# A change to a kernel

A Trainium2 kernel in Tile for eight cores. Each change is traced through the code before it is run; then its result is given, and at the end why.

## The inputs

From the reference program:

~~~python
D_MODEL = 2048
BATCH = 1
SEQ = 256
DEPTH = 1
HEAD_DIM = 128
N_MIX_HEADS = D_MODEL // HEAD_DIM
N_HEADS_A = 4
N_HEADS_B = 6
N_HEADS_C = 6
DILATED_PATTERNS = ((128, 1), (512, 4), (2048, 16))
C_HEADS_PER_PATTERN = N_HEADS_C // len(DILATED_PATTERNS)
OUT_WIDTH = (N_HEADS_A + N_HEADS_B + C_HEADS_PER_PATTERN) * HEAD_DIM
MOBA_BLOCK = 256
MOBA_TOPK = 3
MOBA_Q_CHUNK = 64
SB_Q_BLOCK = 128
ROPE_THETA = 10000.0
MEM_LEN = 256
CROSS_HEADS = 4
CROSS_HEAD_DIM = 128
D_FF = 4 * D_MODEL
RMS_EPS = 1e-6
NEG_INF = -1e30
kernel_name = "hybrid_moba_stickbreak_dilated_block"
_drawn_inputs = setup_float32
def setup_float32(seed: int = 0) -> dict:
    key = jax.random.key(0)
    ks = jax.random.split(key, 17)
    f32 = jnp.float32
    def nrm(k, shape, scale):
        return jax.random.normal(k, shape, f32) * scale
    def gain(k, shape):
        return 1.0 + 0.02 * jax.random.normal(k, shape, f32)
    cw = CROSS_HEADS * CROSS_HEAD_DIM
    return {
        "x": nrm(ks[0], (BATCH, SEQ, D_MODEL), 1.0),
        "mem": nrm(ks[1], (BATCH, MEM_LEN, D_MODEL), 1.0),
        "g_mix": gain(ks[2], (DEPTH, D_MODEL)),
        "w_in": nrm(ks[3], (DEPTH, D_MODEL, 3 * N_MIX_HEADS * HEAD_DIM), D_MODEL ** -0.5),
        "g_out_a": gain(ks[4], (DEPTH, N_HEADS_A * HEAD_DIM)),
        "g_out_b": gain(ks[5], (DEPTH, N_HEADS_B * HEAD_DIM)),
        "g_out_c": gain(ks[6], (DEPTH, C_HEADS_PER_PATTERN * HEAD_DIM)),
        "w_out": nrm(ks[7], (DEPTH, OUT_WIDTH, D_MODEL), OUT_WIDTH ** -0.5),
        "g_cross": gain(ks[8], (DEPTH, D_MODEL)),
        "g_mem": gain(ks[9], (D_MODEL,)),
        "w_cq": nrm(ks[10], (DEPTH, D_MODEL, cw), D_MODEL ** -0.5),
        "w_ckv": nrm(ks[11], (DEPTH, D_MODEL, 2 * cw), D_MODEL ** -0.5),
        "w_co": nrm(ks[12], (DEPTH, cw, D_MODEL), cw ** -0.5),
        "g_mlp": gain(ks[13], (DEPTH, D_MODEL)),
        "w_up": nrm(ks[14], (DEPTH, D_MODEL, D_FF), D_MODEL ** -0.5),
        "w_down": nrm(ks[15], (DEPTH, D_FF, D_MODEL), D_FF ** -0.5),
        "g_final": gain(ks[16], (D_MODEL,)),
    }
def setup_float32(seed=0):
    import zlib
    import numpy as np
    out = dict(_drawn_inputs(seed))
    spreads = {}
    factors = {'g_out_a': 6.711,
     'g_out_b': 5.355,
     'g_out_c': 8.0,
     'g_cross': 8.0,
     'g_mem': 8.0,
     'g_mlp': 10.331,
     'g_final': 8.506}
    for name, (base, spread) in spreads.items():
        noise = np.random.default_rng([zlib.crc32(name.encode()), seed]).standard_normal(out[name].shape)
        drawn = base * np.exp(spread * noise) if base else spread * noise
        out[name] = __import__('jax').numpy.asarray(drawn.astype(out[name].dtype))
    for name, factor in factors.items():
        out[name] = (out[name] * factor).astype(out[name].dtype)
    return out
def setup_inputs():
    return {k: jnp.asarray(v).astype(jnp.bfloat16) for k, v in setup_float32(0).items()}
~~~

## The kernel

This version passes the check below.

~~~python
import numpy as np
import ml_dtypes
from concourse import mybir
import concourse.bass as bass
BF = mybir.dt.bfloat16
F32 = mybir.dt.float32
HF = mybir.dt.float16
U16 = mybir.dt.uint16
AF = mybir.ActivationFunctionType
ALU = mybir.AluOpType
AX = mybir.AxisListType
G8 = [list(range(8))]
ALLC = ("core_a", "core_b", "hbm")
NEG = -1.0e30
EPS = 1e-6
def input_shard_spec():
    return {
        "w_out": (None, None, ALLC),
        "w_cq": (None, ALLC, None),
        "w_ckv": (None, None, ("core_a", "core_b")),
        "mem": (None, "hbm", None),
        "w_co": (None, None, ALLC),
        "w_up": (None, None, ALLC),
        "w_down": (None, ALLC, None),
        "g_cross": (None, ALLC),
        "g_mlp": (None, ALLC),
        "g_final": (ALLC,),
    }
def _tables():
    inv = 1.0 / (10000.0 ** (np.arange(0, 128, 2, dtype=np.float64) / 128))
    ang = np.arange(256, dtype=np.float64)[None, :] * inv[:, None]
    cos = np.concatenate([np.cos(ang)] * 2, 0).astype(np.float32)
    sin = np.concatenate([np.sin(ang)] * 2, 0).astype(np.float32)
    trig = np.zeros((8, 128, 512), np.float32)
    flags = np.zeros((8, 128, 4), np.float32)
    tab = np.zeros((8, 128, 1024), np.float32)
    q = np.arange(256)[:, None]
    k = np.arange(256)[None, :]
    d = q - k
    for c in range(8):
        isA, isB, isC = c < 2, 2 <= c < 5, c >= 5
        if isB:
            trig[c, :, 0:256] = 1.0
            ok = d > 0
        else:
            trig[c, :, 0:256] = cos
            trig[c, :, 256:512] = sin
            ok = d >= 0
            if c == 5:
                ok = ok & (d <= 128)
            if c == 6:
                ok = ok & (d % 4 == 0)
            if c == 7:
                ok = ok & (d % 16 == 0)
        m = np.where(ok, 0.0, NEG).astype(np.float32)
        mt = m.T
        tab[c, :, 0:256] = mt[0:128, :]
        tab[c, :, 256:384] = mt[128:256, 128:256]
        tab[c, :, 384:512] = m[0:128, 0:128]
        tab[c, :, 512:768] = m[128:256, :]
        if isB:
            kk = np.arange(128)
            tab[c, :, 768:896] = -(kk[:, None] >= kk[None, :]).astype(np.float32)
            tab[c, :, 896:1024] = -1.0
        flags[c, :, 0] = float(not isB)
        flags[c, :, 1] = float(isA)
        flags[c, :, 2] = 1.0 - float(isA)
        flags[c, :, 3] = float(isC)
    sel = np.zeros((8, 128, 23), np.float32)
    for c in range(8):
        sel[c, :, 21] = float(c < 4)
        sel[c, :, 22] = float(c >= 4)
        sel[c, :, 20] = (1.0 / 512 if c < 2 else 1.0 / 768) ** 0.5
    for c in range(5):
        for h in range(2):
            sel[c, :, 10 * h + 2 * c + h] = 1.0
    ident = np.eye(128, dtype=np.float32)
    rot = np.zeros((128, 128), np.float32)
    for i in range(64):
        rot[i + 64, i] = -1.0
        rot[i, i + 64] = 1.0
    cst = np.concatenate([ident, rot], 1)
    return trig, np.concatenate([flags, sel], 2), tab, cst
def kernel(tc, ins, outs):
    nc = tc.nc
    V, S, P, T, Q = nc.vector, nc.scalar, nc.gpsimd, nc.tensor, nc.sync
    trig_np, flags_np, tab_np, cst_np = _tables()
    trig_d = nc.inline_tensor(trig_np.astype(np.float16), name="trig_d")
    flags_d = nc.inline_tensor(flags_np, name="flags_d")
    tab_d = nc.inline_tensor(tab_np.astype(ml_dtypes.bfloat16), name="tab_d")
    cst_d = nc.inline_tensor(cst_np.astype(ml_dtypes.bfloat16), name="cst_d")
    ENG = mybir.EngineType
    with tc.sbuf_pool(name="sb", bufs=1) as sb, tc.psum_pool(name="ps", bufs=1) as pp, \
            tc.manual_schedule(engines={ENG.PE, ENG.Activation, ENG.DVE, ENG.Pool, ENG.SP}):
        def st(name, shape, dt=BF, tag=None):
            return sb.tile(shape, dt, name=name, tag=tag or name)
        def acc(name, shape=(128, 512), dt=F32):
            return pp.tile(list(shape), dt, name=name, tag="acc", bufs=6)
        def tps(name, shape, dt=F32):
            return pp.tile(list(shape), dt, name=name, tag="tp", bufs=2)
        def after(load, trigger):
            tc.add_manual_dep(load.ins, trigger.ins.name,
                              mybir.DependencyInfo(mybir.DependencyClass.Sync, mybir.DependencyReason.DATA),
                              reason="load behind an exchange")
        gr = st("gr", [32, 128])
        S.dma_start(out=gr[0:16], in_=ins["g_mix"][0].rearrange("(c p) -> c p", p=128))
        cst = st("cst", [128, 256])
        S.dma_start(out=cst[:], in_=cst_d[:, :])
        S.preload_act_table_set("natural_log_exp_and_others")
        ident, rot = cst[:, 0:128], cst[:, 128:256]
        xs = st("xs", [128, 2, 2048])
        for t in range(2):
            for k in range(2):
                Q.dma_start(out=xs[:, t, k * 1024:(k + 1) * 1024],
                            in_=ins["x"][0, t * 128:(t + 1) * 128, k * 1024:(k + 1) * 1024])
        pid = Q.partition_id()
        w_in = ins["w_in"][0].rearrange("(c p) e -> p c e", p=128)
        wq, wk, wv = st("wq", [128, 16, 256]), st("wk", [128, 16, 256]), st("wv", [128, 16, 256])
        def load_win(w, off, order=(0, 1, 2, 3)):
            for i in order:
                Q.dma_start(out=w[:, 4 * i:4 * i + 4], in_=w_in[:, 4 * i:4 * i + 4, bass.ds(pid * 256 + off, 256)])
        load_win(wk, 2048, (0, 2, 1, 3))
        ms = st("ms", [128, 1, 2048])
        Q.dma_start(out=ms[:, 0], in_=ins["mem"][0])
        trig = st("trig", [128, 512], HF)
        Q.dma_start(out=trig[:], in_=trig_d.rearrange("c p f -> (c p) f")[bass.ds(pid * 128, 128), :])
        flags = st("flags", [128, 27], F32)
        Q.dma_start(out=flags[:], in_=flags_d.rearrange("c p f -> (c p) f")[bass.ds(pid * 128, 128), :])
        load_win(wq, 0)
        tab = st("tab", [128, 1024])
        Q.dma_start(out=tab[:], in_=tab_d.rearrange("c p f -> (c p) f")[bass.ds(pid * 128, 128), :])
        load_win(wv, 4096)
        wo = st("wo", [128, 12, 256])
        w_out = ins["w_out"][0].rearrange("(c p) e -> p c e", p=128)
        w_ckv = ins["w_ckv"][0].rearrange("(c p) e -> p c e", p=128)
        wkv = st("wkv", [128, 16, 256])
        for i in range(4):
            Q.dma_start(out=wkv[:, 4 * i:4 * i + 4], in_=w_ckv[:, 4 * i:4 * i + 4])
        xc = st("xc", [128, 2, 256])
        P.dma_start(out=gr[16:32], in_=ins["g_mem"].rearrange("(c p) -> c p", p=128))
        gr2 = st("gr2", [16, 128])
        P.dma_start(out=gr2[0:4], in_=ins["g_out_a"][0].rearrange("(c p) -> c p", p=128))
        P.dma_start(out=gr2[4:10], in_=ins["g_out_b"][0].rearrange("(c p) -> c p", p=128))
        P.dma_start(out=gr2[10:12], in_=ins["g_out_c"][0].rearrange("(c p) -> c p", p=128))
        P.dma_start(out=gr2[12:14], in_=ins["g_cross"][0].rearrange("(c p) -> c p", p=128))
        P.dma_start(out=gr2[14:16], in_=ins["g_mlp"][0].rearrange("(c p) -> c p", p=128))
        zero = st("zero", [128, 512])
        V.memset(zero[:], 0.0)
        wrm = tps("wrm", [128, 512])
        def warm(n):
            for _ in range(n):
                T.matmul(wrm[:], zero[:, 0:128], zero[:], start=True, stop=True)
        warm(10)
        cc1 = st("cc1", [128, 4], F32)
        V.memset(cc1[:, 0:1], EPS)
        V.memset(cc1[:, 1:2], 1.0)
        V.memset(cc1[:, 2:3], float(-0.5 * np.log(128.0)))
        epsc, onec, lsc = cc1[:, 0:1], cc1[:, 1:2], cc1[:, 2:3]
        ones = st("ones", [128, 128])
        V.memset(ones[:], 1.0)
        identh = st("identh", [128, 128], HF)
        def rstd(out, ss, n, bias=None):
            S.activation(out, ss, AF.Ln, bias=epsc, scale=1.0 / n)
            if bias is None:
                S.activation(out, out, AF.Exp, scale=-0.5)
            else:
                S.activation(out, out, AF.Exp, scale=-0.5, bias=bias)
        PCS = [(0, 0, 128), (0, 128, 128), (1, 0, 128), (1, 128, 96), (1, 224, 32)]
        XS = [4, 0, 0, 0, 0]
        E6 = [(0, 0, 256), (1, 0, 128), (1, 128, 96), (1, 224, 32)]
        ev0 = [st(f"ev0{t}", [128, 8, 2], F32) for t in range(2)]
        ev1 = [st(f"ev1{t}", [128, 8, 264], HF) for t in range(2)]
        ev2 = [st(f"ev2{t}", [128, 8, 66], HF) for t in range(2)]
        ev3 = [st(f"ev3{t}", [128, 8, 64], HF) for t in range(2)]
        ev4 = [st(f"ev4{t}", [128, 8, 256]) for t in range(2)]
        ev5 = [st(f"ev5{i}", [128, 8, n + XS[i]]) for i, (t, c0, n) in enumerate(PCS)]
        ev6 = [st(f"ev6{i}", [128, 8, n + (2 if c0 + n == 256 else 0)]) for i, (t, c0, n) in enumerate(E6)]
        ev7 = st("ev7", [128, 8, 128], HF)
        evs = (ev7, *ev0, *ev1, *ev2, *ev3, *ev4, *ev5, *ev6)
        with tc.collective(replica_groups=G8, shared_outs=[e[:] for e in evs], sems=len(evs)) as cc:
            sems = dict(zip([id(e) for e in evs], cc.sems))
            AG = "R p f -> S p R f"
            A2A = "R p S f -> S p R f"
            def xchg(dst, src, **kw):
                sem = sems[id(dst)]
                inc = cc.remote_dma_broadcast_einops(dst[:].bitcast(U16), src[:].bitcast(U16), remote_sem=sem, **kw)
                trig_ = cc.last_trigger
                cc.wait_inc(sem, inc, acquire=[dst[:]])
                return trig_
            gt = st("gt", [128, 48], F32)
            gmix, gmem, gout, gcr, gml = gt[:, 0:16], gt[:, 16:32], gt[:, 32:44], gt[:, 44:46], gt[:, 46:48]
            fS, fA, nfA, fC, fN, fH0, fH1 = (flags[:, i:i + 1] for i in (0, 1, 2, 3, 24, 25, 26))
            junk = st("junk", [128, 1024])
            junkv = st("junkv", [128, 1024])
            def turn_pe(src, t, dg, g):
                tp = acc("tpx", (128, 4, 128))
                for c in range(4):
                    c2 = g * 4 + c
                    T.matmul(tp[:, c], src[:, t, c2 * 128:(c2 + 1) * 128], dg[:], start=(c == 0), stop=True, skip_group_check=True)
                return tp
            def turn_out(tp, dst, gains, t, g, on_act):
                if gains is None:
                    o = dst[:, g * 4:g * 4 + 4, t * 128:(t + 1) * 128]
                    S.activation(o, tp[:], AF.Copy) if on_act else V.tensor_copy(o, tp[:])
                elif on_act:
                    for c in range(4):
                        S.activation(dst[:, g * 4 + c, t * 128:(t + 1) * 128], tp[:, c], AF.Copy, scale=gains[:, g * 4 + c:g * 4 + c + 1])
                else:
                    V.tensor_tensor(dst[:, g * 4:g * 4 + 4, t * 128:(t + 1) * 128], tp[:],
                                    gains[:, g * 4:g * 4 + 4].unsqueeze(2).to_broadcast([128, 4, 128]), ALU.mult)
            def sq_part(src, t, k, ssq):
                o = k * 1024
                S.activation(junk[:, 0:512], src[:, t, o:o + 512], AF.Square, accum_out=ssq[:, 4 * t + 2 * k:4 * t + 2 * k + 1])
                V.scalar_tensor_tensor(junkv[:, 0:512], src[:, t, o + 512:o + 1024], 1.0, src[:, t, o + 512:o + 1024], ALU.mult, ALU.mult,
                                       accum_out=ssq[:, 4 * t + 2 * k + 1:4 * t + 2 * k + 2])
            ssx = st("ssx", [128, 8], F32)
            rx = st("rx", [128, 2], F32)
            hT = st("hT", [128, 16, 256], HF)
            dgx = [st(f"dgx{t}", [128, 128], HF) for t in range(2)]
            sq_part(xs, 0, 0, ssx)
            sq_part(xs, 0, 1, ssx)
            V.tensor_reduce(rx[:, 0:1], ssx[:, 0:4], AX.X, ALU.add)
            rstd(rx[:, 0:1], rx[:, 0:1], 2048.0)
            gp = tps("gp", [128, 32], BF)
            T.transpose(gp[:], gr[:], ident[0:32, 0:32])
            V.tensor_copy(gt[:, 0:32], gp[:])
            sq_part(xs, 1, 0, ssx)
            V.tensor_scalar(dgx[0][:], ident, rx[:, 0:1], None, ALU.mult)
            tp0 = [turn_pe(xs, 0, dgx[0], g) for g in range(4)]
            sq_part(xs, 1, 1, ssx)
            V.tensor_reduce(rx[:, 1:2], ssx[:, 4:8], AX.X, ALU.add)
            rstd(rx[:, 1:2], rx[:, 1:2], 2048.0)
            V.tensor_copy(identh[:], ident)
            turn_out(tp0[0], hT, gmix, 0, 0, False)
            turn_out(tp0[1], hT, gmix, 0, 1, True)
            V.tensor_scalar(dgx[1][:], ident, rx[:, 1:2], None, ALU.mult)
            turn_out(tp0[2], hT, gmix, 0, 2, False)
            turn_out(tp0[3], hT, gmix, 0, 3, False)
            tp1 = [turn_pe(xs, 1, dgx[1], g) for g in range(4)]
            for g in range(4):
                turn_out(tp1[g], hT, gmix, 1, g, g in (1, 3))
            kps = {}
            def projk(t, cs):
                if 0 in cs:
                    kps[t] = acc(f"kps{t}", (128, 2, 128))
                for c in cs:
                    for h in range(2):
                        T.matmul(kps[t][:, h], wk[:, c, h * 128:(h + 1) * 128], hT[:, c, t * 128:(t + 1) * 128],
                                 start=(c == 0 and h == 0), stop=(c == 15), skip_group_check=True)
            projk(0, range(16))
            ssm = st("ssm", [128, 4], F32)
            rm = st("rm", [128, 1], F32)
            dgme = st("dgme", [128, 128], HF)
            sq_part(ms, 0, 0, ssm)
            sq_part(ms, 0, 1, ssm)
            V.tensor_reduce(rm[:], ssm[:], AX.X, ALU.add)
            rstd(rm[:], rm[:], 2048.0)
            def rope_mul(pt, nm, a, n, tt=None):
                if tt is None:
                    tt = []
                b = 256 * len(tt)
                tt.append(st(f"t{len(tt)}{nm}", [128, 2, n], HF))
                V.tensor_tensor(tt[-1][:], pt[:], trig[:, b + a:b + a + n].unsqueeze(1).to_broadcast([128, 2, n]), ALU.mult)
                return tt if len(tt) == 2 else rope_mul(pt, nm, a, n, tt)
            def rope_sum(tt, nm, n, scale):
                rp = tps(f"rp{nm}", [128, 2, n])
                T.matmul(rp[:], ident, tt[0][:], start=True, stop=False)
                T.matmul(rp[:], rot, tt[1][:], start=False, stop=True)
                r = st(f"{nm}r", [128, 2, n], HF)
                S.activation(r[:], rp[:], AF.Copy, scale=scale)
                return r
            memT = st("memT", [128, 16, 128], HF, tag="xs")
            qps = {}
            def projq(t, cs):
                if 0 in cs:
                    qps[t] = acc(f"qps{t}", (128, 2, 128))
                for c in cs:
                    for h in range(2):
                        T.matmul(qps[t][:, h], wq[:, c, h * 128:(h + 1) * 128], hT[:, c, t * 128:(t + 1) * 128],
                                 start=(c == 0 and h == 0), stop=(c == 15), skip_group_check=True)
            vps = {}
            vv = st("vv", [128, 2, 2, 128], HF)
            def projv(t, cs):
                if 0 in cs:
                    vps[t] = acc(f"vps{t}", (128, 2, 128))
                for c in cs:
                    T.matmul(vps[t][:], hT[:, c, t * 128:(t + 1) * 128], wv[:, c], start=(c == 0), stop=(c == 15))
            gsel, gown = st("gsel", [128, 2, 10], F32), st("gown", [128, 2], F32)
            def gains():
                gp1 = tps("gp1", [128, 16], BF)
                T.transpose(gp1[:], gr2[:], ident[0:16, 0:16])
                V.tensor_copy(gt[:, 32:48], gp1[:])
                V.tensor_tensor(gsel[:], flags[:, 4:24].rearrange("p (h j) -> p h j", h=2),
                                gout[:, 0:10].unsqueeze(1).to_broadcast([128, 2, 10]), ALU.mult)
                V.tensor_reduce(gown[:], gsel[:], AX.X, ALU.add)
                V.tensor_scalar(gown[:], gown[:], fC, None, ALU.add)
            projq(0, range(16))
            kt = rope_mul(kps[0], "k0", 0, 128)
            V.tensor_scalar(dgme[:], ident, rm[:], None, ALU.mult)
            kr = [rope_sum(kt, "k0", 128, 1.0), None]
            mtp = [turn_pe(ms, 0, dgme, g) for g in range(4)]
            qt0 = rope_mul(qps[0], "q0", 0, 128)
            qr = [rope_sum(qt0, "q0", 128, float(128 ** -0.5)), None]
            for g in range(2):
                turn_out(mtp[g], memT, gmem, 0, g, False)
            NB = [128, 256]
            maskT, maskQ = [tab[:, 0:128], tab[:, 128:384]], [tab[:, 384:512], tab[:, 512:768]]
            negU, negO = tab[:, 768:896], tab[:, 896:1024]
            mnb = [st(f"mnb{t}", [128, 2]) for t in range(2)]
            m4 = [st(f"m4{t}", [128, 2], F32) for t in range(2)]
            zc = [st(f"zc{t}", [128, 2, NB[t]], F32) for t in range(2)]
            sp = [st(f"sp{t}", [128, 2, NB[t]], HF) for t in range(2)]
            pT = [st(f"pT{t}", [128, 2, NB[t]], HF) for t in range(2)]
            dgm = [st(f"dgm{t}", [128, 2, 128]) for t in range(2)]
            cfac = [st(f"cfac{t}", [128, 2], F32) for t in range(2)]
            mmin = [st(f"mmin{t}", [128, 2], F32) for t in range(2)]
            sc = [st(f"sc{t}", [128, 2], F32) for t in range(2)]
            pe1 = [st(f"pe1{t}", [128, 264], HF) for t in range(2)]
            os_ = [st(f"os{t}", [128, 2, 128], HF) for t in range(2)]
            sT, sq, lp = [None, None], [None, None], [None, None]
            PS = {}
            def att_sT(t):
                n = NB[t]
                sT[t] = acc(f"sT{t}", (128, 2, n))
                T.matmul(sT[t][:], ident, maskT[t].unsqueeze(1).to_broadcast([128, 2, n]), start=True, stop=False, skip_group_check=True)
                for h in range(2):
                    for b in range(t + 1):
                        T.matmul(sT[t][:, h, b * 128:(b + 1) * 128], kr[b][:, h], qr[t][:, h], start=False,
                                 stop=(h == 1 and b == t), skip_group_check=True)
                V.tensor_scalar(zc[t][:], sT[t][:], 40.0, None, ALU.min)
            def att_se(t):
                S.activation(zc[t][:], zc[t][:], AF.Exp)
            def att_sl(t):
                S.activation(zc[t][:], zc[t][:], AF.Ln, bias=onec)
            def att_sq(t):
                n = NB[t]
                sq[t] = acc(f"sq{t}", (128, 2, n))
                T.matmul(sq[t][:], ident, maskQ[t].unsqueeze(1).to_broadcast([128, 2, n]), start=True, stop=False, skip_group_check=True)
                for h in range(2):
                    for b in range(t + 1):
                        T.matmul(sq[t][:, h, b * 128:(b + 1) * 128], qr[t][:, h], kr[b][:, h], start=False, stop=(h == 1 and b == t), skip_group_check=True)
                V.tensor_reduce(mnb[t][:], sq[t][:], AX.X, ALU.max, negate=True)
                pay = P.tensor_scalar(m4[t][:], mnb[t][:], fS, None, ALU.mult)
                xchg(ev0[t], m4[t], repeat=AG)
                P.tensor_tensor(dgm[t][:], ident.unsqueeze(1).to_broadcast([128, 2, 128]), m4[t][:].unsqueeze(2).to_broadcast([128, 2, 128]), ALU.mult)
                return pay
            def att_sp(t):
                V.scalar_tensor_tensor(sp[t][:], sT[t][:], 60000.0, zc[t][:], ALU.min, ALU.max)
            def att_p(t):
                for b in range(t + 1):
                    T.matmul(sT[t][:, :, b * 128:(b + 1) * 128], ones[:], dgm[t][:], start=False, stop=False, skip_group_check=True)
                T.matmul(sT[t][:], negU, sp[t][:], start=False, stop=(t == 0), skip_group_check=True)
                if t:
                    T.matmul(sT[t][:, :, 0:128], negO, sp[t][:, :, 128:256], start=False, stop=True, skip_group_check=True)
                S.activation(pT[t][:], sT[t][:], AF.Exp)
            def att_v(t):
                S.activation(vv[:, t], vps[t][:], AF.Copy)
            def att_o1(t):
                V.tensor_reduce(mmin[t][:], ev0[t][:, 5:8].rearrange("p r h -> p h r"), AX.X, ALU.min)
                V.tensor_tensor(mmin[t][:], mmin[t][:], m4[t][:], ALU.subtract)
                S.activation(cfac[t][:], mmin[t][:], AF.Exp, scale=fC)
            def att_o2(t):
                lp[t] = tps(f"lp{t}", [128, 2])
                for h in range(2):
                    for b in range(t + 1):
                        T.matmul(lp[t][:, h:h + 1], pT[t][:, h, b * 128:(b + 1) * 128], ones[:, 0:1], start=(h == 0 and b == 0), stop=(b == t), skip_group_check=True)
                o = PS["o", t] = acc(f"o{t}", (128, 2, 128))
                for h in range(2):
                    for b in range(t + 1):
                        T.matmul(o[:, h], pT[t][:, h, b * 128:(b + 1) * 128], vv[:, b, h], start=(h == 0 and b == 0), stop=(b == t), skip_group_check=True)
                pes = pe1[t][:, 256:264].bitcast(F32)
                V.tensor_scalar(sc[t][:], lp[t][:], fA, nfA, ALU.mult, ALU.add)
                V.reciprocal(sc[t][:], sc[t][:])
                V.tensor_tensor(sc[t][:], sc[t][:], cfac[t][:], ALU.mult)
                V.tensor_tensor(pes[:, 2:4], lp[t][:], cfac[t][:], ALU.mult)
            def att_o3(t):
                V.tensor_tensor(os_[t][:], PS["o", t][:], sc[t][:].unsqueeze(2).to_broadcast([128, 2, 128]), ALU.mult)
            def att_send(t):
                pes = pe1[t][:, 256:264].bitcast(F32)
                tp = tps("tpo", [128, 2, 128], HF)
                for h in range(2):
                    T.transpose(tp[:, h], os_[t][:, h], identh[:])
                for h in range(2):
                    S.activation(junk[:, 0:128], os_[t][:, h], AF.Square, scale=fN, accum_out=pes[:, h:h + 1])
                pay = V.tensor_tensor(pe1[t][:, 0:256].rearrange("p (h q) -> p h q", h=2), tp[:],
                                      gown[:].unsqueeze(2).to_broadcast([128, 2, 128]), ALU.mult)
                xchg(ev1[t], pe1[t], repeat=AG)
                return pay
            att_sT(0)
            att_se(0)
            att_sl(0)
            t00 = att_sq(0)
            for i in range(3):
                after(Q.dma_start(out=wo[:, 4 * i:4 * i + 4], in_=w_out[:, 4 * i:4 * i + 4]), t00)
            after(Q.dma_start(out=xc[:], in_=ins["x"][0].rearrange("(t p) d -> p t d", p=128)[:, :, bass.ds(pid * 256, 256)]), t00)
            gains()
            projv(0, range(0, 13))
            att_sp(0)
            att_o1(0)
            att_p(0)
            projv(0, range(13, 16))
            att_v(0)
            turn_out(mtp[2], memT, gmem, 0, 2, True)
            projk(1, range(0, 6))
            att_o2(0)
            att_o3(0)
            projk(1, range(6, 16))
            t10 = att_send(0)
            turn_out(mtp[3], memT, gmem, 0, 3, True)
            kt = rope_mul(kps[1], "k1", 128, 128)
            projq(1, range(0, 10))
            kr[1] = rope_sum(kt, "k1", 128, 1.0)
            projq(1, range(10, 16))
            qt1 = rope_mul(qps[1], "q1", 128, 128)
            wcq = st("wcq", [128, 2, 512])
            wco = st("wco", [128, 4, 256])
            wup = st("wup", [128, 16, 1024])
            w_up = ins["w_up"][0].rearrange("(c p) e -> p c e", p=128)
            def load_up(a, b, trigger):
                for c in range(a, b):
                    after(Q.dma_start(out=wup[:, c], in_=w_up[:, c]), trigger)
            def load_cq(trigger):
                after(Q.dma_start(out=wcq[:], in_=ins["w_cq"][0].rearrange("(c p) e -> p c e", p=128)), trigger)
            def load_co(trigger):
                after(Q.dma_start(out=wco[:], in_=ins["w_co"][0].rearrange("(c p) e -> p c e", p=128)), trigger)
            kc, vc, vT = st("kc", [128, 256], HF), st("vc", [128, 256], HF), st("vT", [128, 256], HF)
            pe7 = st("pe7", [128, 8, 128], HF)
            kvt = st("kvt", [128, 256], HF)
            def kvproj(cs):
                if 0 in cs:
                    PS["kv"] = acc("kvp", (128, 2, 128))
                kvp = PS["kv"]
                for c in cs:
                    for h in range(2):
                        T.matmul(kvp[:, h], wkv[:, c, h * 128:(h + 1) * 128], memT[:, c], start=(c == 0 and h == 0), stop=(c == 15), skip_group_check=True)
            def kvsend():
                pv = pe7[:].rearrange("p (a l b) t -> p a l b t", a=2, l=2)
                pay = None
                for h in range(2):
                    o, i_ = pv[:, :, h], PS["kv"][:, h].unsqueeze(1).unsqueeze(1).to_broadcast([128, 2, 2, 128])
                    pay = S.activation(o, i_, AF.Copy)
                xchg(ev7, pe7, rearrange=A2A)
                return pay
            def kvpick(v):
                a = 4 * v
                V.tensor_scalar(kvt[:], ev7[:, a:a + 2].rearrange("p r t -> p (r t)"), fH0, None, ALU.mult)
                V.scalar_tensor_tensor((vT if v else kc)[:], ev7[:, a + 2:a + 4].rearrange("p r t -> p (r t)"), fH1, kvt[:], ALU.mult, ALU.add)
            def vturn():
                vp = tps("vtp", [128, 2, 128], HF)
                for j in range(2):
                    T.transpose(vp[:, j], vT[:, j * 128:(j + 1) * 128], identh[:])
                S.activation(vc[:], vp[:].rearrange("p t d -> p (t d)"), AF.Copy)
            Lr = [st(f"Lr{t}", [128, 2], F32) for t in range(2)]
            tl = [st(f"tl{t}", [128, 2], F32) for t in range(2)]
            ss = [st(f"ss{t}", [128, 3], F32) for t in range(2)]
            p16 = [st(f"p16{t}", [128, 3, 256], HF) for t in range(2)]
            x1g = [st(f"x1g{t}", [128, 2, 128], HF) for t in range(2)]
            x1m = [st(f"x1m{t}", [128, 2, 128], F32) for t in range(2)]
            xsq = [st(f"xsq{t}", [128, 2, 128]) for t in range(2)]
            x2 = [st(f"x2{t}", [128, 256], F32) for t in range(2)]
            pe2 = [st(f"pe2{t}", [128, 8, 66], HF) for t in range(2)]
            for t in range(2):
                V.memset(pe2[t][64:128, :, 64:66], 0.0)
            def op1(t):
                e = ev1[t]
                es = e[:, :, 256:264].bitcast(F32)
                mt, msq = (st(f"{n}{t}", [128, 2, 128], HF) for n in ("mix", "msq"))
                mf = mt[:].rearrange("p h t -> p (h t)")
                V.tensor_tensor(mf, e[:, 5, 0:256], e[:, 6, 0:256], ALU.add)
                V.tensor_tensor(mf, mf, e[:, 7, 0:256], ALU.add)
                S.activation(msq[:], mt[:], AF.Square, scale=1.0 / 16)
                PS["mg", t], PS["msq", t] = mt, msq
            def op1b(t):
                es = ev1[t][:, :, 256:264].bitcast(F32)
                V.tensor_reduce(Lr[t][:], es[:, 5:8, 2:4].rearrange("p r s -> p s r"), AX.X, ALU.add)
                V.reciprocal(Lr[t][:], Lr[t][:])
                V.tensor_reduce(ss[t][:, 0:1], es[:, 0:2, 0:2], AX.XY, ALU.add)
                V.tensor_reduce(ss[t][:, 1:2], es[:, 2:5, 0:2], AX.XY, ALU.add)
                rstd(ss[t][:, 0:2], ss[t][:, 0:2], 1.0)
            def op2(t, Rs):
                e = ev1[t]
                if 0 in Rs:
                    PS["pAB", t] = [acc(f"pAB{t}{i}", (128, 256)) for i in range(2)]
                pAB = PS["pAB", t]
                for R in Rs:
                    for h in range(2):
                        T.matmul(pAB[int(R > 1)][:], e[:, R, h * 128:(h + 1) * 128], wo[:, 2 * R + h],
                                 start=(R in (0, 2) and h == 0), stop=(h == 1 and R in (1, 4)))
            def op3a(t):
                pC = PS["pC", t] = acc(f"pC{t}", (128, 2, 256))
                for h in range(2):
                    T.matmul(pC[:, h], PS["mg", t][:, h], woc[:, h], start=(h == 0), stop=True, skip_group_check=True)
            def op3b(t):
                csp = PS["cs", t] = tps("cs", [128, 2])
                for h in range(2):
                    T.matmul(csp[:, h:h + 1], PS["msq", t][:, h], ones[:, 0:1], start=(h == 0), stop=True, skip_group_check=True)
            pcs = [st(f"pcs{t}", [128, 256], HF) for t in range(2)]
            def op4(t):
                S.activation(pcs[t][:], PS["pC", t][:, 0], AF.Copy, scale=Lr[t][:, 0:1])
                V.tensor_tensor(tl[t][:], Lr[t][:], PS["cs", t][:], ALU.mult)
                V.scalar_tensor_tensor(tl[t][:], tl[t][:], 1.0, Lr[t][:], ALU.mult, ALU.mult, accum_out=ss[t][:, 2:3])
            def op5(t):
                rstd(ss[t][:, 2:3], ss[t][:, 2:3], 1.0)
                S.activation(p16[t][:, 0], PS["pAB", t][0][:], AF.Copy, scale=ss[t][:, 0:1])
                V.tensor_scalar(p16[t][:, 1], PS["pAB", t][1][:], ss[t][:, 1:2], None, ALU.mult)
                V.scalar_tensor_tensor(pcs[t][:], PS["pC", t][:, 1], Lr[t][:, 1:2], pcs[t][:], ALU.mult, ALU.add)
            def op6(t):
                V.tensor_scalar(p16[t][:, 2], pcs[t][:], ss[t][:, 2:3], None, ALU.mult)
            def x1a(t):
                x1T = PS["x1T", t] = acc(f"x1T{t}", (128, 2, 128))
                for i in (4, 0, 1, 2):
                    for j in range(2):
                        src = xc[:, t, j * 128:(j + 1) * 128] if i == 4 else p16[t][:, i, j * 128:(j + 1) * 128]
                        T.matmul(x1T[:, j], src, ident if i == 4 else identh[:], start=(i == 4 and j == 0), stop=(i == 2), skip_group_check=True)
                V.tensor_tensor(x1g[t][:], x1T[:], gcr.unsqueeze(2).to_broadcast([128, 2, 128]), ALU.mult)
            def x1s(t):
                S.activation(xsq[t][:], PS["x1T", t][:], AF.Square)
            def xsum(t):
                P.tensor_tensor(x2[t][:], xc[:, t], p16[t][:, 0], ALU.add)
                P.tensor_tensor(x2[t][:], x2[t][:], p16[t][:, 1], ALU.add)
                P.tensor_tensor(x2[t][:], x2[t][:], p16[t][:, 2], ALU.add)
            def x1b(t):
                qp = [acc(f"qp{t}{g}", (128, 2, 128)) for g in range(2)]
                for h in range(4):
                    for j in range(2):
                        T.matmul(qp[h // 2][:, h % 2], wcq[:, j, h * 128:(h + 1) * 128], x1g[t][:, j],
                                 start=(h % 2 == 0 and j == 0), stop=(j == 1), skip_group_check=True)
                s1p = tps("s1p", [64, 2])
                for u in range(2):
                    for j in range(2):
                        T.matmul(s1p[:, u:u + 1], xsq[t][:, j, u * 64:(u + 1) * 64], ones[:, 0:1], start=(u == 0 and j == 0), stop=(j == 1), skip_group_check=True)
                V.tensor_copy(pe2[t][:, 0:4, 0:64], qp[0][:].rearrange("p h (u q) -> p (h u) q", u=2))
                S.activation(pe2[t][:, 4:8, 0:64], qp[1][:].rearrange("p h (u q) -> p (h u) q", u=2), AF.Copy)
                pay = V.tensor_copy(pe2[t][0:64, :, 64:66].bitcast(F32).rearrange("p (h u) o -> p h (u o)", h=4),
                              s1p[:].unsqueeze(1).to_broadcast([64, 4, 2]))
                xchg(ev2[t], pe2[t], rearrange=A2A)
                return pay
            def x1c(t):
                V.tensor_tensor(x1m[t][:], PS["x1T", t][:], gml.unsqueeze(2).to_broadcast([128, 2, 128]), ALU.mult)
            r1 = [st(f"r1{t}", [64, 1], F32) for t in range(2)]
            nm = [st(f"nm{t}", [64, 1], F32) for t in range(2)]
            px = [st(f"px{t}", [64, 256], HF) for t in range(2)]
            lx = [st(f"lx{t}", [128, 64], F32) for t in range(2)]
            pxT = [st(f"pxT{t}", [128, 2, 64], HF) for t in range(2)]
            pe3 = [st(f"pe3{t}", [128, 64], HF) for t in range(2)]
            qc = [st(f"qc{t}", [128, 64], HF) for t in range(2)]
            def cr0(t):
                e = ev2[t]
                qs = tps("qs", [128, 64])
                for R in range(8):
                    T.matmul(qs[:], identh[:], e[:, R, 0:64], start=(R == 0), stop=(R == 7))
                V.tensor_copy(qc[t][:], qs[:])
            def cr1(t):
                e = ev2[t]
                sx = acc(f"sx{t}", (64, 256))
                T.matmul(sx[:], qc[t][:], kc[:], start=True, stop=True)
                V.tensor_reduce(r1[t][:], e[0:64, :, 64:66].bitcast(F32).rearrange("p r o -> p (r o)"), AX.X, ALU.add)
                S.activation(r1[t][:], r1[t][:], AF.Ln, bias=epsc[0:64], scale=1.0 / 2048)
                S.activation(r1[t][:], r1[t][:], AF.Exp, scale=-0.5, bias=lsc[0:64])
                V.reduce_max(nm[t][:], sx[:], axis=AX.X, negate=True)
                V.tensor_tensor(nm[t][:], nm[t][:], r1[t][:], ALU.mult)
                S.activation(px[t][:], sx[:], AF.Exp, bias=nm[t][:], scale=r1[t][:])
            def cr2(t):
                ptp = tps("ptp", [128, 2, 64], HF)
                for j in range(2):
                    T.transpose(ptp[:, j], px[t][:, j * 128:(j + 1) * 128], identh[0:64, 0:64])
                PS["ptp", t] = ptp
            def cr3a(t):
                V.tensor_copy(pxT[t][:], PS["ptp", t][:])
            def cr3(t):
                lb = tps("lb", [128, 64])
                for j in range(2):
                    T.matmul(lb[:], ones[:], pxT[t][:, j], start=(j == 0), stop=(j == 1))
                ox = tps("ox", [128, 64])
                for j in range(2):
                    T.matmul(ox[:], vc[:, j * 128:(j + 1) * 128], pxT[t][:, j], start=(j == 0), stop=(j == 1))
                V.reciprocal(lx[t][:], lb[:])
                pay = V.tensor_tensor(pe3[t][:], ox[:], lx[t][:], ALU.mult)
                xchg(ev3[t], pe3[t], repeat=AG)
                return pay
            def co(t):
                oT = ev3[t][:].rearrange("p (h u) q -> p h (u q)", h=4)
                x2p = [acc(f"x2p{t}{j}", (128, 128)) for j in range(2)]
                pe4 = st(f"pe4{t}", [128, 256])
                for j in range(2):
                    for h in range(4):
                        T.matmul(x2p[j][:], wco[:, h, j * 128:(j + 1) * 128], oT[:, h], start=(h == 0), stop=(h == 3))
                    pay = V.scalar_tensor_tensor(pe4[:, j * 128:(j + 1) * 128], x2p[j][:], gml[:, j:j + 1], x1m[t][:, j], ALU.mult, ALU.add)
                xchg(ev4[t], pe4, repeat=AG)
                return pay
            ss2 = st("ss2", [128, 2], F32)
            def resid(t):
                oT = ev3[t][:].rearrange("p (h u) q -> p h (u q)", h=4)
                x2q = acc(f"x2q{t}", (128, 256))
                for h in range(4):
                    T.matmul(x2q[:], oT[:, h], wco[:, h], start=(h == 0), stop=(h == 3))
                V.tensor_tensor(x2[t][:], x2[t][:], x2q[:], ALU.add)
                S.activation(junk[:, 0:256], x2[t][:], AF.Square, accum_out=ss2[:, t:t + 1])
            w_dn = ins["w_down"][0].rearrange("(c p) e -> p c e", p=128)
            wdn = []
            gfin = st("gfin", [128, 256])
            def load_down(a, b, gate=None):
                for k in range(a, b):
                    i = k // 2
                    if k % 2 == 0:
                        wdt[i] = st(f"wdn{i}", [128, 2, 2048], tag=("wk", "wq", "wv", "ms")[i])
                    ld = Q.dma_start(out=wdt[i][:, k % 2], in_=w_dn[:, k])
                    if gate is not None:
                        after(ld, gate)
                    wdn.append(wdt[i][:, k % 2])
            wdt = {}
            up = {}
            u2 = [st(f"u2{t}", [128, 8, 128]) for t in range(2)]
            def mlp_up(t, cs):
                if 0 in cs:
                    up[t] = [acc(f"up{t}{b}", (128, 4, 128)) for b in range(2)]
                for c in cs:
                    for f in range(8):
                        T.matmul(up[t][f // 4][:, f % 4], wup[:, c, f * 128:(f + 1) * 128], ev4[t][:, c // 2, (c % 2) * 128:(c % 2) * 128 + 128],
                                 start=(c == 0 and f % 4 == 0), stop=(c == 15), skip_group_check=True)
            def mlp_act(t):
                for b in range(2):
                    ur = st(f"ur{b}", [128, 4, 128], F32)
                    S.activation(ur[:], up[t][b][:], AF.Relu)
                    V.tensor_tensor(u2[t][:, 4 * b:4 * b + 4], ur[:], ur[:], ALU.mult)
            woc = st("woc", [128, 2, 256], HF)
            P.tensor_tensor(woc[:], wo[:, 10:12], gout[:, 10:12].unsqueeze(2).to_broadcast([128, 2, 256]), ALU.mult)
            load_cq(t10)
            load_up(0, 2, t10)
            kvproj(range(0, 6))
            qr[1] = rope_sum(qt1, "q1", 128, float(128 ** -0.5))
            kvproj(range(6, 9))
            att_sT(1)
            att_se(1)
            op2(0, range(0, 2))
            op1(0)
            att_sl(1)
            op1b(0)
            t01 = att_sq(1)
            load_up(2, 4, t01)
            op3a(0)
            op2(0, range(2, 3))
            op3b(0)
            op2(0, range(3, 5))
            op4(0)
            op5(0)
            op6(0)
            att_sp(1)
            kvproj(range(9, 16))
            t7 = kvsend()
            att_p(1)
            x1a(0)
            x1s(0)
            att_o1(1)
            projv(1, range(0, 4))
            t20 = x1b(0)
            projv(1, range(4, 16))
            att_v(1)
            kvpick(0)
            att_o2(1)
            cr0(0)
            att_o3(1)
            t11 = att_send(1)
            load_up(4, 5, t20)
            load_co(t11)
            load_up(5, 7, t11)
            cr1(0)
            kvpick(1)
            vturn()
            xsum(0)
            x1c(0)
            op2(1, range(0, 2))
            cr2(0)
            op1(1)
            cr3a(0)
            op1b(1)
            op2(1, range(2, 3))
            t30 = cr3(0)
            load_up(7, 9, t30)
            op3a(1)
            op3b(1)
            op2(1, range(3, 5))
            op4(1)
            op5(1)
            op6(1)
            t40 = co(0)
            x1a(1)
            x1s(1)
            t21 = x1b(1)
            xsum(1)
            x1c(1)
            resid(0)
            load_up(9, 15, t21)
            mlp_up(0, range(0, 1))
            cr0(1)
            mlp_up(0, range(1, 2))
            cr1(1)
            mlp_up(0, range(2, 5))
            cr2(1)
            cr3a(1)
            mlp_up(0, range(5, 6))
            load_up(15, 16, t21)
            t31 = cr3(1)
            load_down(0, 1, t31)
            mlp_up(0, range(6, 9))
            t41 = co(1)
            load_down(1, 8, t41)
            Q.dma_start(out=gfin[:], in_=ins["g_final"][:].partition_broadcast(128))
            mlp_up(0, range(9, 12))
            resid(1)
            mlp_up(0, range(12, 16))
            mlp_act(0)
            mlp_up(1, range(0, 16))
            mlp_act(1)
            r2s = st("r2s", [128, 2], F32)
            x3 = st("x3", [128, 2, 256], F32)
            pe5 = [st(f"pe5{i}", [128, 8, n + XS[i]]) for i, (t, c0, n) in enumerate(PCS)]
            pe6 = [st(f"pe6{i}", [128, n + (2 if c0 + n == 256 else 0)]) for i, (t, c0, n) in enumerate(E6)]
            s3 = st("s3", [128, 2, 5], F32)
            V.memset(s3[:], 0.0)
            V.tensor_copy(pe5[0][:, :, 128:132].bitcast(F32), ss2[:].unsqueeze(1).to_broadcast([128, 8, 2]))
            rf = st("rf", [128, 2], F32)
            ot = [st(f"ot{t}", [128, 8, 256], tag=("hT", "xs")[t]) for t in range(2)]
            yps = {}
            def down(i, fs=range(8)):
                t, c0, n = PCS[i]
                if 0 in fs:
                    yps[i] = [acc(f"yp{i}{g}", (128, 4, n)) for g in range(2)]
                for f in fs:
                    wr = wdn[f].rearrange("p (S e) -> p S e", S=8)[:, :, c0:c0 + n]
                    for g in range(2):
                        T.matmul(yps[i][g][:], u2[t][:, f], wr[:, g * 4:(g + 1) * 4], start=(f == 0), stop=(f == 7))
                if 7 in fs:
                    V.tensor_copy(pe5[i][:, 0:4, 0:n], yps[i][0][:])
                    S.activation(pe5[i][:, 4:8, 0:n], yps[i][1][:], AF.Copy)
                    xchg(ev5[i], pe5[i], rearrange=A2A)
            def gather(i):
                t, c0, n = PCS[i]
                ysum = tps(f"ysum{i}", [128, n])
                e = ev5[i]
                for R in range(8):
                    T.matmul(ysum[:], ident, e[:, R, 0:n], start=(R == 0), stop=(R == 7))
                if i == 0:
                    V.tensor_reduce(r2s[:], e[:, :, n:n + 4].bitcast(F32).rearrange("p r o -> p o r"), AX.X, ALU.add)
                    V.tensor_scalar(r2s[:], r2s[:], 1.0 / 2048, EPS, ALU.mult, ALU.add)
                    V.reciprocal(r2s[:], r2s[:])
                sl = slice(c0, c0 + n)
                V.scalar_tensor_tensor(x3[:, t, sl], ysum[:], r2s[:, t:t + 1], x2[t][:, sl], ALU.mult, ALU.add)
                S.activation(junk[:, 0:n], x3[:, t, sl], AF.Square, accum_out=s3[:, t, i:i + 1])
                k = [k for k, (t_, a, m) in enumerate(E6) if t_ == t and a <= c0 < a + m][0]
                a, m = E6[k][1:]
                pay = V.tensor_tensor(pe6[k][:, c0 - a:c0 - a + n], x3[:, t, sl], gfin[:, sl], ALU.mult)
                if c0 + n == 256:
                    V.tensor_reduce(pe6[k][:, m:m + 2].bitcast(F32), s3[:, t], AX.X, ALU.add)
                if c0 + n == a + m:
                    xchg(ev6[k], pe6[k], repeat=AG)
                return pay
            def finish(t, trigger=None):
                es = [(e, c0, n) for e, (t_, c0, n) in zip(ev6, E6) if t_ == t]
                e, c0, n = es[-1]
                V.tensor_reduce(rf[:, t:t + 1], e[:, :, n:n + 2].bitcast(F32).rearrange("p r o -> p (r o)"), AX.X, ALU.add)
                rstd(rf[:, t:t + 1], rf[:, t:t + 1], 2048.0)
                hs = (0, 8) if t == 0 else (0, 4, 8)
                for a, b in zip(hs, hs[1:]):
                    m = (a + 3 * b) // 4
                    for e, c0, n in es:
                        V.tensor_scalar(ot[t][:, a:m, c0:c0 + n], e[:, a:m, 0:n], rf[:, t:t + 1], None, ALU.mult)
                        S.activation(ot[t][:, m:b, c0:c0 + n], e[:, m:b, 0:n], AF.Copy, scale=rf[:, t:t + 1])
                    if t:
                        store(t, a, b)
            def store(t, a, b):
                return Q.dma_start(out=outs[0][0, t * 128:(t + 1) * 128, a * 256:b * 256], in_=ot[t][:, a:b].rearrange("p r e -> p (r e)"))
            down(0)
            down(1)
            gather(0)
            down(2, range(0, 4))
            gather(1)
            down(2, range(4, 8))
            finish(0)
            down(3)
            gather(2)
            down(4)
            gather(3)
            tr6 = gather(4)
            after(store(0, 0, 8), tr6)
            finish(1)
~~~

## The check

Each version is built for the chip and then run in the instruction-level simulator with its race detector on. The run must end, and the outputs must be finite and agree with the reference within bounds. A version can fail by a data race, a semaphore race, a deadlock, NaN or inf, wrong values, a read of memory that it has not written, or a refusal by the build. The simulator fills memory that was never written with NaN and refuses most reads of bytes that still belong to an earlier tile. Tile gives a tile its slot at its first write; tiles of one tag take their slots in the order in which the code first writes them, while other ready work may be reordered; a deadlock over slots is found when the kernel is built. The race detector takes semaphore waits and drains, with what follows from them, as order. Queue order serves between TensorE's matmuls and transposes, except in the row-tile case below; on another engine it does not order a compute instruction's write after an earlier compute instruction's read, whatever the distance. It also counts as data races, when nothing orders them, two engines on one PSUM bank and 32-partition quadrant, reads included; two matmuls from different row tiles of one tiling mode into one bank and quadrant; and two Pool instructions in which different Q7 cores both read or both write the same 16 partitions, the cores being counted from each operand's start partition. A wait on an engine's compute instruction covers its earlier compute instructions. Most reads of SBUF or PSUM bytes last written under another tensor's name are refused, padding included.

## Change 1, to the kernel above

~~~diff
--- before.py
+++ after.py
@@ -134,8 +134,6 @@
         w_out = ins["w_out"][0].rearrange("(c p) e -> p c e", p=128)
         w_ckv = ins["w_ckv"][0].rearrange("(c p) e -> p c e", p=128)
         wkv = st("wkv", [128, 16, 256])
-        for i in range(4):
-            Q.dma_start(out=wkv[:, 4 * i:4 * i + 4], in_=w_ckv[:, 4 * i:4 * i + 4])
         xc = st("xc", [128, 2, 256])
         P.dma_start(out=gr[16:32], in_=ins["g_mem"].rearrange("(c p) -> c p", p=128))
         gr2 = st("gr2", [16, 128])
@@ -224,9 +222,11 @@
             gp = tps("gp", [128, 32], BF)
             T.transpose(gp[:], gr[:], ident[0:32, 0:32])
             V.tensor_copy(gt[:, 0:32], gp[:])
+            warm(3)
             sq_part(xs, 1, 0, ssx)
             V.tensor_scalar(dgx[0][:], ident, rx[:, 0:1], None, ALU.mult)
             tp0 = [turn_pe(xs, 0, dgx[0], g) for g in range(4)]
+            warm(3)
             sq_part(xs, 1, 1, ssx)
             V.tensor_reduce(rx[:, 1:2], ssx[:, 4:8], AX.X, ALU.add)
             rstd(rx[:, 1:2], rx[:, 1:2], 2048.0)
@@ -339,8 +339,8 @@
                 for h in range(2):
                     for b in range(t + 1):
                         T.matmul(sq[t][:, h, b * 128:(b + 1) * 128], qr[t][:, h], kr[b][:, h], start=False, stop=(h == 1 and b == t), skip_group_check=True)
-                V.tensor_reduce(mnb[t][:], sq[t][:], AX.X, ALU.max, negate=True)
-                pay = P.tensor_scalar(m4[t][:], mnb[t][:], fS, None, ALU.mult)
+                pay = V.tensor_reduce(mnb[t][:], sq[t][:], AX.X, ALU.max, negate=True)
+                P.tensor_scalar(m4[t][:], mnb[t][:], fS, None, ALU.mult)
                 xchg(ev0[t], m4[t], repeat=AG)
                 P.tensor_tensor(dgm[t][:], ident.unsqueeze(1).to_broadcast([128, 2, 128]), m4[t][:].unsqueeze(2).to_broadcast([128, 2, 128]), ALU.mult)
                 return pay
@@ -390,21 +390,23 @@
             att_se(0)
             att_sl(0)
             t00 = att_sq(0)
-            for i in range(3):
+            for i in range(4):
+                after(Q.dma_start(out=wkv[:, 4 * i:4 * i + 4], in_=w_ckv[:, 4 * i:4 * i + 4]), t00)
+            for i in range(1):
                 after(Q.dma_start(out=wo[:, 4 * i:4 * i + 4], in_=w_out[:, 4 * i:4 * i + 4]), t00)
             after(Q.dma_start(out=xc[:], in_=ins["x"][0].rearrange("(t p) d -> p t d", p=128)[:, :, bass.ds(pid * 256, 256)]), t00)
             gains()
             projv(0, range(0, 13))
             att_sp(0)
+            att_p(0)
             att_o1(0)
-            att_p(0)
             projv(0, range(13, 16))
             att_v(0)
-            turn_out(mtp[2], memT, gmem, 0, 2, True)
-            projk(1, range(0, 6))
+            projk(1, range(0, 4))
             att_o2(0)
             att_o3(0)
-            projk(1, range(6, 16))
+            turn_out(mtp[2], memT, gmem, 0, 2, True)
+            projk(1, range(4, 16))
             t10 = att_send(0)
             turn_out(mtp[3], memT, gmem, 0, 3, True)
             kt = rope_mul(kps[1], "k1", 128, 128)
@@ -550,13 +552,13 @@
                 for R in range(8):
                     T.matmul(qs[:], identh[:], e[:, R, 0:64], start=(R == 0), stop=(R == 7))
                 V.tensor_copy(qc[t][:], qs[:])
+                V.tensor_reduce(r1[t][:], e[0:64, :, 64:66].bitcast(F32).rearrange("p r o -> p (r o)"), AX.X, ALU.add)
+                S.activation(r1[t][:], r1[t][:], AF.Ln, bias=epsc[0:64], scale=1.0 / 2048)
+                S.activation(r1[t][:], r1[t][:], AF.Exp, scale=-0.5, bias=lsc[0:64])
             def cr1(t):
                 e = ev2[t]
                 sx = acc(f"sx{t}", (64, 256))
                 T.matmul(sx[:], qc[t][:], kc[:], start=True, stop=True)
-                V.tensor_reduce(r1[t][:], e[0:64, :, 64:66].bitcast(F32).rearrange("p r o -> p (r o)"), AX.X, ALU.add)
-                S.activation(r1[t][:], r1[t][:], AF.Ln, bias=epsc[0:64], scale=1.0 / 2048)
-                S.activation(r1[t][:], r1[t][:], AF.Exp, scale=-0.5, bias=lsc[0:64])
                 V.reduce_max(nm[t][:], sx[:], axis=AX.X, negate=True)
                 V.tensor_tensor(nm[t][:], nm[t][:], r1[t][:], ALU.mult)
                 S.activation(px[t][:], sx[:], AF.Exp, bias=nm[t][:], scale=r1[t][:])
@@ -625,46 +627,48 @@
                     V.tensor_tensor(u2[t][:, 4 * b:4 * b + 4], ur[:], ur[:], ALU.mult)
             woc = st("woc", [128, 2, 256], HF)
             P.tensor_tensor(woc[:], wo[:, 10:12], gout[:, 10:12].unsqueeze(2).to_broadcast([128, 2, 256]), ALU.mult)
+            for i in range(1, 3):
+                after(Q.dma_start(out=wo[:, 4 * i:4 * i + 4], in_=w_out[:, 4 * i:4 * i + 4]), t10)
+            after(Q.dma_start(out=xc[:], in_=ins["x"][0].rearrange("(t p) d -> p t d", p=128)[:, :, bass.ds(pid * 256, 256)]), t10)
             load_cq(t10)
-            load_up(0, 2, t10)
-            kvproj(range(0, 6))
+            op2(0, range(0, 2))
             qr[1] = rope_sum(qt1, "q1", 128, float(128 ** -0.5))
-            kvproj(range(6, 9))
+            op1(0)
+            op1b(0)
+            op2(0, range(2, 3))
+            op3a(0)
+            op3b(0)
             att_sT(1)
             att_se(1)
-            op2(0, range(0, 2))
-            op1(0)
-            att_sl(1)
-            op1b(0)
-            t01 = att_sq(1)
-            load_up(2, 4, t01)
-            op3a(0)
-            op2(0, range(2, 3))
-            op3b(0)
             op2(0, range(3, 5))
             op4(0)
             op5(0)
+            att_sl(1)
             op6(0)
+            t01 = att_sq(1)
+            load_up(0, 2, t01)
             att_sp(1)
-            kvproj(range(9, 16))
-            t7 = kvsend()
-            att_p(1)
+            kvproj(range(0, 8))
             x1a(0)
             x1s(0)
+            kvproj(range(8, 14))
+            t20 = x1b(0)
+            load_up(2, 4, t20)
+            kvproj(range(14, 16))
+            t7 = kvsend()
             att_o1(1)
-            projv(1, range(0, 4))
-            t20 = x1b(0)
-            projv(1, range(4, 16))
+            att_p(1)
+            projv(1, range(0, 6))
+            cr0(0)
+            projv(1, range(6, 16))
             att_v(1)
+            att_o2(1)
             kvpick(0)
-            att_o2(1)
-            cr0(0)
+            cr1(0)
             att_o3(1)
             t11 = att_send(1)
-            load_up(4, 5, t20)
             load_co(t11)
-            load_up(5, 7, t11)
-            cr1(0)
+            load_up(4, 7, t11)
             kvpick(1)
             vturn()
             xsum(0)
~~~

### Trace

1. Hunks in order.
 - The four early `wkv` loads go.
 - `warm(3)` is added twice: matmuls into `wrm` (tag "tp").
 - `att_sq` returns the DVE `tensor_reduce` instead of the Pool `tensor_scalar`; this becomes `t00` and `t01`.
 - After `att_sq(0)`: four `wkv` loads are gated on `t00`, and the `wo` loop shrinks to `range(1)`. `att_o1(0)` moves behind `att_p(0)`, and `turn_out(mtp[2]...)` moves behind `att_o3(0)`.
 - The `r1` statistics move from `cr1` to `cr0`.
 - After the `woc` line: `wo` loads for `range(1, 3)` and a second `xc` load, both gated on `t10`.
 - The middle schedule of `op*`, `kvproj`, `att_*(1)` and `x1*(0)` is reordered; "acc" has 6 slots and "tp" has 2.

2. Early `wkv` removal. The readers are `kvproj`, `wkv[:, c, h * 128:(h + 1) * 128]`. The first call is now `kvproj(range(0, 8))`, after `att_sp(1)`. The new loads write `wkv[:, 4 * i:4 * i + 4]` for i = 0, 1, 2, 3, so chunks 0..15 are all written right behind `att_sq(0)`, before any reader in code order. Tracked dependencies make the matmuls wait.

3. `warm(3)` twice. Does `wrm` still hold its slot? "tp" is first written in the order `wrm`, `gp`, then `rpk0`, `rpq0`. Two slots hold `wrm` and `gp`. Both added calls stand before `rope_sum(kt, "k0", ...)`, so `rpk0` takes whichever slot is released first, and neither release depends on `rpk0`. `zero` was set by the memset. Output is 512 fp32, one bank. Closed.

4. `pay = V.tensor_reduce(...)`. It is used only as the trigger in `after`. The gated loads touch `wkv`, `wo`, `xc` and `wup`, none of which the reduce feeds. `m4[t]` is still written by `P.tensor_scalar` before `xchg(ev0[t], m4[t], ...)`. Only the timing of loads moves.

5. `att_p(0)` ahead of `att_o1(0)`. `att_p` reads `dgm[0]`, `sp[0]` and `ones`: `dgm` was written by Pool in `att_sq(0)`, `sp` by `att_sp(0)` just before. `att_o1` writes `cfac[0]`, read first in `att_o2(0)`, which is still later. `turn_out(mtp[2])` on ScalarE now follows `att_o3(0)` and precedes every `kvproj`, so `memT` chunks 8..11 are written in time.

6. Does holding `mtp[2]` longer exhaust "acc"? Live tiles:
 - At `sT0`: `mtp[2]`, `mtp[3]`, `sT0` = 3; with `sq0`, 4; with `vps0`, 5.
 - `att_p(0)` frees `sT0`, `att_v(0)` frees `vps0`, and the reduce frees `sq0`.
 - At `kps1`: `mtp[2]`, `mtp[3]`, `kps1` = 3; with `o0`, 4. Even with late frees, each reader stands earlier on its own queue and waits for nothing later on PE.
No cycle here.

7. Statistics in `cr0`. `r1[t]` is written from `ev2[t]`, acquired by the `xchg` in `x1b(t)`; `epsc` and `lsc` were set by memsets. `cr1` uses `r1[t]` after `cr0` in both rounds. `e[0:64, :, 64:66]` is covered by `pe2`'s last copy. Closed.

8. The split `wo` loads; real indices. `wo` is `[128, 12, 256]`.
 - `for i in range(1):` writes `wo[:, 0:4]` only, behind `t00`.
 - Next in code order to touch `wo`: `P.tensor_tensor(woc[:], wo[:, 10:12], gout[:, 10:12]..., ALU.mult)`. This line is context; it did not move.
 - After it: `for i in range(1, 3):` writes `wo[:, 4:8]` for i = 1 and `wo[:, 8:12]` for i = 2.
So who writes `wo[:, 10:12]` before the Pool multiply? In the old code i = 2 of `range(3)` wrote chunks 8..11 ahead of it. Now no line does.

9. Could a dependency turn this round? The tracker builds edges from the order of the code: the read comes first, the write second, so the edge between them is write-after-read, and the DMA into `wo[:, 8:12]` waits for the Pool instruction. The load also waits on `t10`. The Pool read therefore sees bytes no instruction has written, on every schedule. `wo` has a tag of its own, and no printed earlier tile fills those columns. The shape is `[128, 2, 256]`, wholly unwritten.

10. Where the bytes go: `woc` feeds `op3a`, `T.matmul(pC[:, h], PS["mg", t][:, h], woc[:, h], ...)`, then `pcs`, `p16[t][:, 2]`, `x1T`, and so all of the output. NaN would follow if the read itself were let through, but the read comes first.

11. `op2`: `wo[:, 2 * R + h]`. `range(0, 2)` uses chunks 0..3, loaded; R = 2..4 use chunks 4..9, written by the new loop ahead of these calls. Those are sound; only 10:12 is not.

12. Second `xc` load: the same bytes are written again, with the first load ordered before it as write-after-write; the readers `x1a` and `xsum` come later. It is redundant and harmless.

13. Middle schedule, a build-time deadlock.
 - "acc": `pAB00`, `pAB01`, `pC0`, `sT1` = 4 live; `op4` and `op5` free three; then `sT1`, `sq1`, `kvp`, `x1T0`, with `sq1` freed; two `qp` give 5 held. `kvsend` frees `kvp`, `att_p(1)` frees `sT1`, then `vps1`, `o1`, `sx0`.
 - "tp": `rpq1`, `cs0`, `s1p`, `qs`, `lp1`, each read by an instruction before the second next is written.
 - Remote waits: `ev1[0]` is sent in `att_send(0)`, `ev0[1]` in `att_sq(1)`, `ev2[0]` in `x1b(0)`, `ev7` in `kvsend`, each ahead of its reader.
 - SP queue: the `wo` loads wait for `t10` and the `woc` read, neither of which needs a later SP instruction.
No cycle, so the build reaches simulation.

14. Weighing. One fault is certain on every schedule: Pool reads `wo[:, 10:12]` before any load of it. It precedes any use of its result, so the forecast is a refused read of memory never written. NaN downstream is the second candidate, if the read is only reported through its values. Nothing marks the version as a probe.

Verdict before the run: it reads memory that it has not written, or goes out of bounds (chance of passing: 2 in 100).

### Result

The version read memory that it had not written, or went out of bounds.

~~~text
concourse.bass_interp.WorkerFailure: Worker process crashed during simulation: 1 (exit code 1), 2 (exit code 1), 3 (exit code 1), 4 (exit code 1), 5 (exit code 1), 6 (exit code 1), 7 (exit code 1), 8 (exit code 1)
Worker 1 raised RuntimeError: Attempt to read data for sbuf tensor wo_137 (id: 16) accessed memory that's uninitialized
(The other workers' errors are in this exception's `raised`, and on stderr.)
~~~

## Trying a fix

Steps 8 and 9 found this fault: the message's `wo_137` is `wo`, which Pool reads at `wo[:, 10:12]` for `woc` before the load with i = 2. The multiply must follow that load and precede `op3a(0)`, so it moves directly behind the loop.

~~~diff
--- before.py
+++ after.py
@@ -627,7 +627,7 @@
                     V.tensor_tensor(u2[t][:, 4 * b:4 * b + 4], ur[:], ur[:], ALU.mult)
             woc = st("woc", [128, 2, 256], HF)
-            P.tensor_tensor(woc[:], wo[:, 10:12], gout[:, 10:12].unsqueeze(2).to_broadcast([128, 2, 256]), ALU.mult)
             for i in range(1, 3):
                 after(Q.dma_start(out=wo[:, 4 * i:4 * i + 4], in_=w_out[:, 4 * i:4 * i + 4]), t10)
+            P.tensor_tensor(woc[:], wo[:, 10:12], gout[:, 10:12].unsqueeze(2).to_broadcast([128, 2, 256]), ALU.mult)
             after(Q.dma_start(out=xc[:], in_=ins["x"][0].rearrange("(t p) d -> p t d", p=128)[:, :, bass.ds(pid * 256, 256)]), t10)
             load_cq(t10)
~~~

The load with i = 2 writes `wo[:, 8:12]` before the multiply in code order, so the Pool read waits for it. Pool now waits for a load behind `t10`, a DVE instruction of `att_send(0)`, which needs nothing later on Pool, so no cycle arises. No tile is added. The remaining risk is a fault of the reordered middle schedule, over "acc" or "tp" slots or an exchange, that the early read hid; a recount finds none. Chance of passing: 88 in 100.

The patched version passed the check.

The run confirms that the multiply now waits for its load and that no second fault stood behind it in the check; the patched version was not run on a chip. The patch cures the fault and keeps both gated `wo` loads. It gives up no part of the change, but Pool's later work, the multiply of `att_sq(1)` included, now queues behind a load gated on `t10`. The second `xc` load is redundant and could go.

## Why change 1 failed

Tile takes dependencies from the order in which the code names accesses. A read printed before the only write of its bytes gets no wait on that write; the write waits for the read. Before the change, `for i in range(3):` behind `t00` wrote all twelve chunks ahead of the multiply, and that alone protected the line, which the change left unmoved.

A chip's result would be harmed: the multiply would take whatever bytes stood in SBUF, and `woc` carries them through `op3a` into the output. Not run on a chip.

The trace in hindsight. The forecast was right: steps 8 and 9 decided it, and both hold. The failing version reached the simulator, so its build had found no deadlock over slots, as steps 6 and 13 forecast. For the same reason the early read could not have hidden such a deadlock, which the remaining risk named before the second run allowed for; it could hide only a fault that shows in simulation. The pass of the patched version bears out steps 7 and 12 for the check: the moved statistics and the second `xc` load raised no fault.

To carry over. When a load is split or moved later, find every reader of each slice, including unmoved lines such as a precomputed product, and check that the load still stands before it in code order; a load printed after its reader waits for the reader instead.
